# A change to a kernel

A Trainium2 kernel in raw Bass. Each change is traced through the code before it is run; then its result is given, and at the end why.

## The inputs

From the reference program:

~~~python
D_MODEL = 2048
BATCH = 1
SEQ = 256
DEPTH = 1
MIX_WIDTH = D_MODEL
DIFF_WIDTH = MIX_WIDTH // 2
MLA_WIDTH = MIX_WIDTH - DIFF_WIDTH
DIFF_HEAD_DIM = 64
DIFF_V_DIM = 2 * DIFF_HEAD_DIM
DIFF_HEADS = DIFF_WIDTH // DIFF_V_DIM
DIFF_ROT_DIM = DIFF_HEAD_DIM // 4
ROPE_THETA = 500000.0
LAMBDA_INIT_STD = 0.1
MLA_V_DIM = 128
MLA_HEADS = MLA_WIDTH // MLA_V_DIM
MLA_NOPE_DIM = 128
MLA_ROPE_DIM = 64
MLA_ROPE_THETA = 10000.0
Q_LORA_RANK = D_MODEL // 4
KV_LORA_RANK = D_MODEL // 8
D_FF = 4 * D_MODEL
Q_BLOCK = 128
NORM_EPS = 1e-6
N_MOD = 6
DIFF_Q_COLS = DIFF_HEADS * 2 * DIFF_HEAD_DIM
DIFF_K_COLS = DIFF_HEADS * 2 * DIFF_HEAD_DIM
DIFF_V_COLS = DIFF_HEADS * DIFF_V_DIM
IN_COLS = DIFF_Q_COLS + DIFF_K_COLS + DIFF_V_COLS + Q_LORA_RANK + KV_LORA_RANK + MLA_ROPE_DIM
FOX_HEADS = 8
FOX_HEAD_DIM = 128
FOX_WIDTH = FOX_HEADS * FOX_HEAD_DIM
NSA_HEADS = 8
NSA_KV_GROUPS = 2
NSA_HPG = NSA_HEADS // NSA_KV_GROUPS
NSA_QK_DIM = 192
NSA_V_DIM = 128
CMP_BLOCK = 32
def setup_inputs(seed=0):
    out = dict(first_inputs(seed))
    for name, value in second_inputs(seed + 1).items():
        if name != "x":
            out[name + "_2"] = value
    return out
def setup_inputs(seed=0):
    import zlib
    import numpy as np
    out = dict(_drawn_inputs(seed))
    spreads = {}
    factors = {'g_norm_mix': 8.0,
     'lambda_q1': 200.0,
     'lambda_k1': 64.0,
     'lambda_q2': 8.0,
     'lambda_k2': 8.0,
     'g_diff_sub': 6.597,
     'g_q_a': 8.0,
     'g_kv_a': 8.0,
     'g_norm_ffn': 3.283,
     'norm_attn_2': 5.527,
     'fox_f_bias_2': 64.0,
     'fox_q_gain_2': 8.0,
     'fox_k_gain_2': 8.0,
     'nsa_q_gain_2': 8.0,
     'nsa_kc_gain_2': 8.0,
     'nsa_ks_gain_2': 8.0,
     'nsa_kw_gain_2': 8.0,
     'cmp_pe_k_2': 8.0,
     'cmp_pe_v_2': 42.794,
     'norm_ffn_2': 4.033}
    for name, (base, spread) in spreads.items():
        noise = np.random.default_rng([zlib.crc32(name.encode()), seed]).standard_normal(out[name].shape)
        drawn = base * np.exp(spread * noise) if base else spread * noise
        out[name] = __import__('jax').numpy.asarray(drawn.astype(out[name].dtype))
    for name, factor in factors.items():
        out[name] = (out[name] * factor).astype(out[name].dtype)
    return out
~~~

## The kernel

This version passes the check below. Parts that the changes do not touch are left out, as marked.

~~~python
from contextlib import ExitStack
import numpy as np
import concourse.bass as bass
from concourse import mybir
F32 = mybir.dt.float32
F32R = mybir.dt.float32r
I32 = mybir.dt.int32
U8 = mybir.dt.uint8
ACT = mybir.ActivationFunctionType
ALU = mybir.AluOpType
AX = mybir.AxisListType.X
P = 128
D = 2048
KD = D // P
T = 256
NT = T // P
CW = 512
RING = 4
EPS = 1e-6
NEG = 1.0e30
HEADS = 8
# ... lines 22 to 25 left out
QH = 192
# ... lines 27 to 31 left out
FOX_W = 1024
# ... lines 33 to 38 left out
GROUPS, HPG = 2, 4
CMP, STRIDE, NB, HID = 32, 16, 15, 256
# ... lines 41 to 46 left out
GATE_M, GATE_F = 3, 5
FOX_FIRST, FOX_STEP = 5, 4
# ... lines 49 to 55 stand in the diff
CMP_SCORES = (26, 27, 28, 29)
CMP_LOADS = 10
# ... lines 58 to 64 left out
class At:
# ... lines 66 to 71 left out
    def slot(self, ring):
        assert self.m % ring == 0
        return self.k % ring
    def round(self, ring):
        return At(self.k // ring, self.m // ring, self.i)
    def val(self, d=0):
        return self.i * self.m + (self.k + d) if self.m else self.k + d
# ... lines 79 to 82 left out
        self.load = self.half = self.acc = 0
# ... lines 84 to 104 left out
def build(nc, A, out):
    ctx = ExitStack()
    with ctx:
        sems = {}
        def S(name):
            if name not in sems:
                sems[name] = ctx.enter_context(nc.semaphore(name))
            return sems[name]
# ... lines 113 to 117 left out
        vecA = sb("vecA", [P, P])
        vecB = sb("vecB", [P, 72])
        modT = sb("modT", [P, 96])
        gmod = sb("gmod", [P, 2 * KD])
        cT = sb("cT", [P, KD])
        stat = sb("stat", [P, 16])
        lamb = sb("lamb", [P, 12])
# ... lines 125 to 135 left out
        raw = sb("w_raw", [P, RING, 4, CW])
# ... lines 137 to 150 left out
        c_wide = place("c_wide", [P, KD, 32], F32, 44)
        ada_rows = [place(f"ada_rows{g}", [P, CW], F32, 46 + 2 * g) for g in range(2)]
        lams = place("lams", [P, 4, 64], F32, 40)
        rowsA = place("rowsA", [P, P], F32, 16)
        rowsB = place("rowsB", [96, P], F32, 16.5)
# ... lines 156 to 161 left out
        xs = place("xs", [P, NT, D], F32, 20)
# ... lines 163 to 177 left out
        q_rope = place("q_rope", [P, NT, CW], F32, 63)
# ... lines 179 to 258 left out
        acc = [ctx.enter_context(nc.psum_tensor(f"acc{b}", [P, NT, CW], F32)) for b in range(2)]
        tp_both = ctx.enter_context(nc.psum_tensor("tp", [P, 2, CW], F32))
        sc_both = ctx.enter_context(nc.psum_tensor("sc", [P, 2, CW], F32))
        tp = [tp_both[:, b, :] for b in range(2)]
        sc = [sc_both[:, b, :] for b in range(2)]
# ... lines 264 to 266 left out
        def down_order(size, s, last):
            seven = seven_pairs(size, last)
            eight = [p for p in range(2 * size) if p not in seven]
            order, before = [], (3, 1, 1, 2) if last else (3,) + (size - 2) * (1,)
# ... lines 271 to 278 left out
        row = {}
        at = 0
        for name, count in (("g_norm_ffn", KD), ("norm_attn_2", KD), ("norm_ffn_2", KD), ("g_q_a", 4), ("g_kv_a", 2),
                            ("g_diff_sub", 1), ("fox_q_gain_2", 1), ("fox_k_gain_2", 1)):
# ... lines 283 to 287 left out
        NROWS = at
        SMALL = 7 + len(row) + 4 + 4
# ... lines 290 to 293 left out
        def query_dest(k):
            if k < 4:
                return slice(0, P), qaT[:, 2 * k:2 * k + 2, :], lamb[:, 8:9]
            lo, h = 64 * ((k - 4) // 2), 2 * (k % 2)
            return slice(lo, lo + 64), qbT[lo:lo + 64, h:h + 2, :], lamb[lo:lo + 64, 9:10]
# ... lines 299 to 315 stand in the diff
        def head_at(g, lag):
            return HEAD_AT.index(g - lag) if g - lag in HEAD_AT else None
# ... lines 318 to 326 left out
        at = 0
        for nth, (kind, c) in enumerate(MERGE):
            merge_first[kind, c], merge_nth[kind, c] = at, nth
# ... lines 330 to 336 stand in the diff
                       if l % RING == L.slot(RING) and (not L.known() or l <= L.k))
            return L.round(RING).times(16).val(16 + 16 * more)
        hi_done, lo_done, half_used = S("hi_done"), S("lo_done"), S("half_used")
        acc_free = [S(f"acc_free{b}") for b in range(2)]
        tp_full = [S(f"tp_full{b}") for b in range(2)]
        tp_free = [S(f"tp_free{b}") for b in range(2)]
        class Ring:
            def __init__(self, sp):
                self.sp, self.last = sp, []
            def __call__(self, L, dst, src, freed_by, count):
                if len(self.last) == RING:
                    sem, value = self.last.pop(0)
                    self.sp.wait_ge(sem, value.val())
                self.last.append((freed_by, count))
                self.sp.dma_start(dst, src).then_inc(raw_loaded[L.slot(RING)], 16)
# ... lines 352 to 355 left out
        def load_chunk(ring, w, row0, col, width, nk, h, L, between=None):
# ... lines 357 to 363 left out
        def split_hi(act, h, L, j, dst, src):
            if j == 0:
                act.wait_ge(raw_loaded[L.slot(RING)], raw_there(L))
            if not h.known() or h.k >= RING:
                act.wait_ge(half_used, h.val(1 - RING))
            nc.scalar.activation(dst, src, ACT.Copy).then_inc(hi_done, 1)
        def split_lo(dve, h, dst, src, hi):
            dve.wait_ge(hi_done, h.val(1))
            nc.vector.tensor_tensor(dst, src, hi.bitcast(F32), ALU.subtract).then_inc(lo_done, 1)
        def half_places(h, L, j, k, width):
            return (w_hi[:, h.slot(RING), 0:k, 0:width], w_lo[:, h.slot(RING), 0:k, 0:width],
                    raw[:, L.slot(RING), 2 * j:2 * j + k, 0:width])
        def mac_after(nk, macs, at_end=False):
# ... lines 377 to 382 left out
        def act_halves(act, nk, width, h, L, after=None, where=(), done=0):
# ... lines 384 to 390 left out
        def dve_halves(dve, nk, width, h, L, after=None, where=(), mac=None, done=0):
# ... lines 392 to 403 left out
        def pe_half(pe, h, b, j, nk, width, st_hi, st_lo, lo_there=None):
# ... lines 405 to 425 left out
        def pe_halves(pe, nk, width, h, a, st_hi, st_lo, before=None, after=None, lo_there=None, first_tile=None, done=0):
# ... lines 427 to 448 left out
        def tp_wait(eng, use):
            eng.wait_ge(tp_full[use.slot(2)], use.round(2).val(1))
            return tp[use.slot(2)], tp_free[use.slot(2)]
        wide_full, wide_free = S("wide_full"), [S(f"wide_free{b}") for b in range(2)]
        def tail_bank(eng, use, u):
            if u % 4 < 2:
                return tp_wait(eng, At(use + 2 * (u // 4) + u % 4))
# ... lines 456 to 459 left out
        def _(sp):
            n = Counts()
            ring = Ring(sp)
            mac_done = S("mac_done")
            macs_so_far = 0
            def ada(m, L):
# ... lines 466 to 477 stand in the diff
                def chunk(c):
                    where = mac_after(nk, macs, macs_at_end and c.known() and c.k == 0)
                    def between(q, L):
                        here = [i for i, after in enumerate(where) if after == q]
# ... lines 482 to 491 left out
            def gate_bias(position, nth):
                group = ADA_ORDER[position]
                sp.wait_ge(S("gate_zero"), nth)
# ... lines 495 to 521 stand in the diff
            n.load += FIRST_LOADS
            n.half += FIRST_HALVES
            weights(A["w_out"][0], 4, KD, macs=4, macs_at_end=True)
# ... lines 525 to 534 left out
            def compress_load(q):
                L, done = At(n.load + 2 * q + 1), At(n.half + 4 * q + 4)
# ... lines 537 to 545 left out
            for kind, c in MERGE:
                w, col = {"gate_a": (w2, GA0), "gate_b": (w2, GB0), "up_a": (A["w_up_fox_2"][0], 0),
# ... lines 548 to 629 left out
        def _(act):
# ... lines 631 to 648 left out
            for name, (at, count) in row.items():
                src = A[name] if len(A[name].shape) == 1 else A[name][0]
                for k in range(1 if name[:4] != "nsa_" else 2):
# ... lines 652 to 658 left out
                    act.dma_start(d, v).then_inc(S("small_loaded"), 16)
                    small += 1
            for d, v in ((w2k[:], A["cmp_w2_k_2"][0].rearrange("(k p) n -> p k n", p=P)),
                         (w2v[:], A["cmp_w2_v_2"][0].rearrange("(k p) n -> p k n", p=P)),
                         (perow[:, 0:QH], A["cmp_pe_k_2"][0]), (perow[:, QH:QH + P], A["cmp_pe_v_2"][0])):
                act.dma_start(d, v).then_inc(S("small_loaded"), 16)
                small += 1
            assert small == SMALL
            act.wait_ge(S("x_loaded"), 16)
            def chunk_squares(tag, c, col=0):
                for t in range(NT):
                    k = col + 4 * t + c
                    last = nc.scalar.activation(sc[t][:], x[:, t, c * CW:(c + 1) * CW], ACT.Square,
                                                accum_out=sums[:, k:k + 1])
                link(last)
                act.sem_inc(S(tag + "_sumsq"), 1)
            def scaled(tag, chunks):
                for c in chunks:
                    cols = slice(c * CW, (c + 1) * CW)
# ... lines 678 to 684 left out
            def norm_under(tag, squares, made, piece):
                def after(j):
                    if j == 0:
                        nc.scalar.activation(stat[:, 15:16], ident[:, 0:1], ACT.Sqrt)
                    elif j == 1:
                        squares()
                        norm(tag)
                        act.wait_ge(S("mod_made"), made)
# ... lines 693 to 699 left out
            def modulated(tag, first_use, scale, shift):
# ... lines 701 to 734 left out
                    def after(j):
                        if c.known() and c.k == 0:
                            if first:
                                first(j)
                        elif j == min(1, nh - 1):
                            drain(c + -1)
                        elif j == 3 and late:
                            late(c + -1)
                        if c.known() and c.k in during:
                            during[c.k](j)
# ... lines 745 to 756 left out
            def copy_out(dst, nk, widths={}, rstd=None):
                nh, half0, acc0 = -(-nk // 2), n.half, n.acc
                def drain(c):
                    w = widths.get(c.k, CW) if c.known() else CW
                    act.wait_ge(half_used, c.times(nh, half0).val(nh))
# ... lines 762 to 765 left out
            def gained_hi(tag, first_use, gain0):
                def piece(p):
                    bank, _ = tp_wait(act, At(first_use + p))
# ... lines 769 to 774 left out
            for c in range(4):
# ... lines 776 to 801 stand in the diff
                    elif name == "w_in":
                        to = proj[:, t, col:col + width]
                    else:
                        to = q_rope[:, t, :] if name == "q_rope" else v_tok[:, t, P * col:P * col + CW]
                    nc.scalar.activation(to, acc[nth % 2][:, t, 0:width], ACT.Copy,
                                         scale=MLA_SCALE if name == "q_nope" else 1.0).then_inc(acc_free[nth % 2], 1)
            def heads_turned(u, dst, pair, scale):
                bank, free = tp_wait(act, At(use + u))
                nc.scalar.activation(dst[:, 2 * pair:2 * pair + 2, :].rearrange("p a b -> p (a b)"), bank[:], ACT.Copy,
                                     scale=scale).then_inc(free, 1)
            def latent_squares(lo, width, col, nth):
# ... lines 813 to 817 left out
                act.sem_inc(S("lat_squares"), 1)
            def latent_hi(u, k0, name):
                bank, _ = tp_wait(act, At(use + u))
# ... lines 821 to 825 left out
            def head_step(g):
                h = head_at(g, 4)
                if h is not None:
                    act.wait_ge(S("diff_max"), h + 1)
                    for c in range(2):
                        for t in range(NT):
                            k = 4 * h + 2 * c + t
                            last = nc.scalar.activation(pd[h % 2][:, c, t, :], sc[c][:, t * T:(t + 1) * T], ACT.Exp,
                                                        bias=mxs[:, k:k + 1], accum_out=sums[:, k:k + 1])
                    last.then_inc(S("diff_exp"), 1)
                h = head_at(g, 8)
                if h is not None:
                    bank, free = tp_wait(act, At(use + TURN_USE[h]))
                    if h >= 2:
                        tp_wait(act, At(use + VALUE_USE[h - 2]))
# ... lines 841 to 845 left out
            def head_squares(h):
# ... lines 847 to 851 left out
                act.sem_inc(S("o_squares"), 1)
            def head_std(part):
                act.wait_ge(S("o_var"), part + 1)
# ... lines 855 to 873 stand in the diff
                    heads_turned(g - 27, dkT, g - 29, 1.0)
# ... lines 875 to 898 left out
                    drained(g - 61)
# ... lines 900 to 913 stand in the diff
            nc.scalar.activation(krT[0][0:64, :], bank[0:64, T:2 * T], ACT.Copy)
# ... lines 915 to 939 left out
            for i in range(HEADS + 1):
                if i < HEADS:
                    act.wait_ge(S("mla_max"), i + 1)
                    for t in range(NT):
                        k = 2 * i + t
                        last = nc.scalar.activation(pm[i % 2][:, t, :], acc[(i + 1) % 2][:, 0, t * T:(t + 1) * T], ACT.Exp,
                                                    bias=mxs[:, 32 + k:33 + k], accum_out=sums[:, 32 + k:33 + k])
# ... lines 947 to 1026 left out
                    def after(j):
                        if j == 3:
                            final_squares(c)
                        elif j == 7:
                            mix2_squares(c)
                        elif j in (10, 12):
                            mix2_piece(2 * c + (j - 10) // 2)
# ... lines 1034 to 1142 left out
                def after(j):
                    fox_part(8 * (c - 1) + j)
                    raw_keys(8 * (c - 1) + j)
                    if c == 5:
                        heads_squared(j)
                    elif c == 6 and j >= 4:
                        oa_piece(j - 4)
# ... lines 1150 to 1380 left out
                    def after(k):
                        if s == 0:
                            if k == 5:
                                hidden_out(At(size - 1))
                        elif k < 3:
                            down_copies(2 * g, n.half - 4, n.acc - 2, k)
# ... lines 1387 to 1416 left out
        def _(dve):
# ... lines 1418 to 1438 left out
                def after(j):
                    if j == 0:
                        drain()
                    elif j == 1:
                        norm(tag, scale)
                        scaled(tag, range(2, 4))
                        piece(0)
                        piece(1)
                    else:
                        piece(j)
# ... lines 1449 to 1455 left out
            V.tensor_copy(c_wide[:], cT[:].unsqueeze(2).to_broadcast([P, KD, 32])).then_inc(S("front_made"), 1)
            macs_so_far = 0
            def mac(m, L):
                position, k = m.k // KD, At(m.k % KD, m.m, m.i)
                a = acc_ada[position]
                dve.wait_ge(raw_loaded[L.slot(RING)], raw_there(L))
# ... lines 1462 to 1465 left out
                if k.known() and k.k == 0 and position not in (GATE_M, GATE_F):
                    V.tensor_scalar(a[:], w, c_k, None, ALU.mult).then_inc(S("mac_done"), 1)
                else:
                    dve.wait_ge(S("mac_done"), m.val())
                    V.scalar_tensor_tensor(a[:], w, c_k, a[:], ALU.mult, ALU.add).then_inc(S("mac_done"), 1)
            def mod_column(g, use):
                bank, free = tp_wait(dve, At(use))
                link(V.tensor_tensor(modT[:, g * KD:(g + 1) * KD], bank[:, 0:KD], vecA[:, g * KD:(g + 1) * KD], ALU.add))
                dve.sem_inc(free, 1)
# ... lines 1475 to 1503 stand in the diff
                    link(V.tensor_tensor(lams[:, 2, :], lams[:, 2, :], lams[:, 3, :], ALU.mult))
                    V.tensor_reduce(lamb[:, 0:1], lams[:, 0, :], AX, ALU.add)
                    V.tensor_reduce(lamb[:, 1:2], lams[:, 2, :], AX, ALU.add).then_inc(S("lambda_dots"), 1)
                elif j == 7:
                    dve.wait_ge(S("lambda_exp"), 1)
                    dve.wait_ge(tp_free[0], 2)
# ... lines 1510 to 1515 left out
            def angles(q):
                turn = (0.25, 0.0)[q]
# ... lines 1518 to 1535 left out
            def modulated(tag, first_use):
                def piece(p):
                    u = At(first_use + p)
                    dve.wait_ge(tp_free[u.slot(2)], u.round(2).val(1))
                    split_sbuf(ttmp[p % 2][:], h_hi[:, 2 * p:2 * p + 2, :], h_lo[:, 2 * p:2 * p + 2, :],
                               S(tag + "_ready"))
                return piece
# ... lines 1543 to 1567 left out
                    def after(j):
                        if c.known() and c.k == 0:
                            if first:
                                first(j)
                        elif j == min(1, nh - 1):
                            drain(c + -1)
                        elif j == 3 and late:
                            late(c + -1)
                        if c.known() and c.k in during:
                            during[c.k](j)
# ... lines 1578 to 1614 left out
            def all_drained(name):
                for b in range(2):
                    dve.wait_ge(acc_free[b], 2 * ((n.acc + 1 - b) // 2))
                dve.sem_inc(S(name), 1)
# ... lines 1619 to 1629 left out
            def rope_part(nth):
                col = first_part(nth)[1]
                dve.wait_ge(acc_free[nth % 2], 2 * (nth // 2) + 2)
                rope(proj[:, :, col:col + CW].rearrange("p t (h d) -> p t h d", d=64), ROPE_D // 2, cosd, sind, 8, rt)
                dve.sem_inc(S("diff_roped"), 1)
# ... lines 1635 to 1647 stand in the diff
                V.tensor_scalar(stat[:, 2 * k:2 * k + 2], sums[:, 32 + 2 * k:34 + 2 * k], 1.0 / width, EPS,
# ... lines 1649 to 1676 left out
            def head_step(g):
# ... lines 1678 to 1697 left out
                if h is not None:
                    bank, free = tp_wait(dve, At(use + VALUE_USE[h]))
# ... lines 1700 to 1703 left out
                    at = At(use + VALUE_USE[h])
# ... lines 1705 to 1719 stand in the diff
                elif g in (16, 22, 38, 46):
# ... lines 1721 to 1739 left out
                elif g == 70:
                    dve.wait_ge(acc_free[0], 10)
                    rope(q_rope[:].rearrange("p t (h d) -> p t h d", d=ROPE_M), ROPE_M // 2, cosm, sinm, HEADS, rt2)
                    dve.sem_inc(S("mla_roped"), 1)
# ... lines 1744 to 1746 left out
                    V.memset(krT[1][0:64, :], 0.0).then_inc(S("mla_roped"), 1)
# ... lines 1748 to 1764 stand in the diff
            head_scaled(1)
            n.half += FIRST_HALVES
            n.load += FIRST_LOADS
# ... lines 1768 to 1889 left out
                    def after(j):
                        if j == 5:
                            gained(c)
                        elif j in (10, 12):
                            mix2_piece(2 * c + (j - 10) // 2)
# ... lines 1895 to 2070 left out
                def after(j):
                    fox_part(8 * (c - 1) + j)
                    raw_keys(8 * (c - 1) + j)
                    if c == 6 and j >= 4:
                        oa_piece(j - 4)
                        if j == 7:
                            for b in range(2):
                                dve.wait_ge(tp_free[b], uses_before(use + 5, b))
                            block_rows(0)
# ... lines 2080 to 2442 left out
                    def after(k):
                        if s == 0:
                            last_hidden(k)
                        else:
                            down_adds(2 * g, n.half, n.acc - 2, k)
# ... lines 2448 to 2488 left out
        def _(pe):
            n = Counts()
            MM, TR = nc.tensor.matmul, pe_transposes
            pe.wait_ge(S("tables_made"), 2)
# ... lines 2493 to 2502 stand in the diff
                pe.wait_ge(S("front_made"), g + 2)
                for i in range(4):
                    last = MM(bank[:, 4 * i:4 * i + 4], ada_rows[g][:, i * P:(i + 1) * P], ident[:, 0:P:32],
                              start=True, stop=True)
                return last
# ... lines 2508 to 2518 stand in the diff
                b = u.slot(2)
                pe.wait_ge(tp_free[b], u.round(2).val())
                pe.wait_ge(S("mac_done"), (g + 1) * KD)
# ... lines 2522 to 2524 left out
            def ada_part(g, use, k0):
                a, u = acc_ada[g], At(use)
                b = u.slot(2)
                if k0 == 0:
                    pe.wait_ge(tp_free[b], u.round(2).val())
                    pe.wait_ge(S("mac_done"), (g + 1) * KD)
                for k in range(k0, k0 + 4):
# ... lines 2532 to 2561 stand in the diff
                        pe.wait_ge(S(tag + f"_xs{t}"), p // 2 + 1)
                    TR(pe, At(first_use + p), grid(xs, 2 * p * P))
                def before(j):
                    if j == 0:
                        for p in range(3):
                            turn(p)
                    pe.wait_ge(S(tag + "_ready"), j + 1)
                def after(j):
                    if j + 3 < KD // 2:
                        turn(j + 3)
                return before, after
            def prepared(tag):
                return (lambda j: pe.wait_ge(S(tag + "_ready"), j + 1)), None
# ... lines 2575 to 2578 left out
            def turned_x(ready, first_use):
                def before(j):
                    u = At(first_use + j)
                    pe.wait_ge(tp_free[u.slot(2)], u.round(2).val(1))
                def after(j):
                    if j in (3, 4):
                        turn_x(ready, first_use, j + 3)
                return before, after
            def weights(chunks, nk, st_hi, st_lo, uniform=None, widths={}, first=(None, None), late=None, during={},
                        lo_there=None, first_tile=None, done=0):
                nh = -(-nk // 2)
                def chunk(c):
                    is_first = c.known() and c.k == 0
                    def after(j):
                        if is_first:
                            if first[1]:
                                first[1](j)
                        elif j == 1 and late:
                            late(c + -1)
                        if c.known() and c.k in during:
                            during[c.k](j)
                    before = first[0] if is_first else None
                    pe_halves(pe, nk, widths.get(c.k, CW) if c.known() else CW, c.times(nh, n.half), c + n.acc,
                              st_hi, st_lo, before, after, lo_there if is_first else None,
                              first_tile if c.known() and c.k == chunks - 1 else None, done if is_first else 0)
# ... lines 2604 to 2610 stand in the diff
                TR(pe, At(use + u), grid(proj, col))
            def head_step(g):
# ... lines 2613 to 2617 left out
                if h is not None:
# ... lines 2619 to 2621 left out
                    pe.wait_ge(tp_free[u.slot(2)], u.round(2).val(1))
                    pe.wait_ge(tp_free[at.slot(2)], at.round(2).val())
# ... lines 2624 to 2642 left out
            def first_step(g):
# ... lines 2644 to 2660 left out
            def turned_half(h, b, j, nk, c_h, c_l):
                pe.wait_ge(lo_done, h.val(1))
                slot = h.slot(RING)
                for head in range(4):
                    cols, dst = slice(head * P, (head + 1) * P), acc[b][:, head // 2, head % 2 * T:(head % 2 + 1) * T]
                    for kt in range(2 * j, 2 * j + 2):
                        for n_th, (w, moving) in enumerate(((w_hi, c_h), (w_lo, c_h), (w_hi, c_l))):
                            last = MM(dst, w[:, slot, kt - 2 * j, cols], moving[:, kt, :],
# ... lines 2669 to 2694 stand in the diff
            def tail_turn(u, blocks):
                if u % 4 < 2:
                    TR(pe, At(use + 2 * (u // 4) + u % 4), blocks)
# ... lines 2698 to 2815 left out
                def before(j):
                    if j in (0, HALF1 // P // 2 - 2):
                        pe.wait_ge(S("f_made"), ffc + (7 if j == 0 else 8))
# ... lines 2819 to 2901 left out
                def after(j):
                    fox_part(8 * (c - 1) + j)
                    raw_keys(8 * (c - 1) + j)
# ... lines 2905 to 3066 left out
                def before(j):
                    if j in (0, 4, 6):
                        wait_hidden(merged_use + {0: 4, 4: 6, 6: 8}[j])
                def after(j):
                    if j == 2:
                        turn_merged(3)
                return before, after
            def when_split(upto, halves, turn_last):
                def before(j):
                    if j in (0, halves - 2):
                        wait_hidden(upto - (2 if j == 0 else 0))
                def after(j):
                    if j == 3:
                        turn_last()
# ... lines 3081 to 3203 left out
~~~

## The check

Each version is built for the chip and then run in the instruction-level simulator with its race detector on. The run must end, and the outputs must be finite and agree with the reference within bounds. A version can fail by a data race, a semaphore race, a deadlock, NaN or inf, wrong values, a read of memory that it has not written, or a refusal by the build. The simulator fills memory that was never written with NaN and refuses most reads of bytes that still belong to an earlier tile.

## Change 1, to the kernel above

~~~diff
--- before.py
+++ after.py
@@ -49,7 +49,10 @@
 RAW_FIRST = 38
 FIRST = (("w_in", 0), ("w_in", 1024), ("w_in", 2048), ("w_in", 512), ("w_in", 1536), ("w_in", 3072), ("w_in", 2560),
          ("w_in", 3584), ("q_rope", 0), ("q_nope", 0), ("q_nope", 4), ("k_nope", 0), ("k_nope", 4), ("v", 0), ("v", 4))
-FIRST_MACS = ((0, 2, 3),) + 6 * ((0, 1, 2, 3),) + ((0, 1, 3), (0,), (), (), (), (0,), (), ())
+FIRST_MACS = 2 * ((2, 3),) + 6 * ((0, 1, 2, 3),) + ((0,), (0,), (0,), (), (0,), (), ())
+FIRST_ORDER = tuple((nth, j) for side in range(2) for nth in range(2) for j in range(4 * side, 4 * side + 4))
+FRONT_WEIGHTS = {0: (0, 0), 3: (0, 1), 8: (1, 0), 12: (1, 1)}
+FRONT_ADA = {0: (1,), 1: (1,), 2: (2,), 3: (1,), 4: (2,), 5: (1,), 6: (2,), 7: (5,)}
 FIRST_TILES = {"w_in": KD, "q_rope": 4, "q_nope": 4, "k_nope": 2, "v": 2}
 HEAD_AT = (30, 33, 36, 39, 53, 56, 59, 62)
 UNIT_FIRST, UNIT_STEP = 28, 2
@@ -299,17 +302,26 @@
         def fox_unit(g, lag):
             u, rest = divmod(g - FOX_FIRST - lag, FOX_STEP)
             return u if rest == 0 and 0 <= u < HEADS else None
-        first_half, first_load, first_mac, at, half = [], {}, {}, 0, 0
+        first_load, first_mac, ada_load = {}, {}, list(range(KD))
+        for at in range(KD + len(FRONT_WEIGHTS)):
+            if at in FRONT_WEIGHTS:
+                first_load[FRONT_WEIGHTS[at]] = at
+            else:
+                ada_load.append(KD + at)
+        at, first_at, first_end = KD + len(FRONT_WEIGHTS), {}, []
         for nth, (name, col) in enumerate(FIRST):
-            first_half.append(half)
-            half += FIRST_TILES[name] // 2
             for q in range(-(-FIRST_TILES[name] // 4)):
-                first_load[nth, q] = at
-                at += 1
+                if (nth, q) not in first_load:
+                    first_load[nth, q] = at
+                    at += 1
                 if q in FIRST_MACS[nth]:
                     first_mac[nth, q] = at
                     at += 1
-        FIRST_HALVES, FIRST_LOADS = half, at
+            for j in range(FIRST_TILES[name] // 2):
+                first_at[nth, j] = FIRST_ORDER.index((nth, j)) if nth < 2 else first_end[-1] + j
+            first_end.append(first_at[nth, FIRST_TILES[name] // 2 - 1] + 1)
+        FIRST_HALVES, FIRST_LOADS = first_end[-1], at
+        FIRST_RUN = FIRST_ORDER + tuple((nth, j) for nth in range(2, len(FIRST)) for j in range(FIRST_TILES[FIRST[nth][0]] // 2))
         def first_part(nth):
             name, col = FIRST[nth]
             return name, col, min(CW, IN1 - col) if name == "w_in" else CW, FIRST_TILES[name]
@@ -330,7 +342,7 @@
             at += MERGE_HALVES[kind]
         MERGE_ALL, MERGE_RUN = at, at + 2 * CMP_LOADS
         raw_loaded = [S(f"raw_loaded{r}") for r in range(RING)]
-        more_rows = {2 * KD + first_load[nth, 0]: FIRST_TILES[name] - 1 for nth, (name, col) in enumerate(FIRST)
+        more_rows = {KD + first_load[nth, 0]: FIRST_TILES[name] - 1 for nth, (name, col) in enumerate(FIRST)
                      if name != "w_in"}
         def raw_there(L):
             more = sum(count for l, count in more_rows.items()
@@ -466,12 +478,27 @@
                 group, k = ADA_ORDER[m.k // KD], At(m.k % KD, m.m, m.i)
                 src = A["w_ada"][0][bass.ds(k.times(P).val(), P), group * D:(group + 1) * D]
                 ring(L, raw[:, L.slot(RING)].rearrange("p a b -> p (a b)"), src, mac_done, m + 1)
-            def ada_loads(count):
-                nonlocal macs_so_far
-                for _ in range(count):
-                    ada(At(macs_so_far), At(n.load))
-                    n.load += 1
-                    macs_so_far += 1
+            def ada_side(m):
+                side, k = m // KD, m % KD
+                L, half = At(ada_load[m]), D // 2
+                src = A["w_ada"][0][k * P:(k + 1) * P, 0:2 * D].rearrange("p (s c) -> p s c", s=2)
+                ring(L, raw[:, L.slot(RING)].rearrange("p (s a) b -> p s (a b)", s=2),
+                     src[:, :, side * half:(side + 1) * half], mac_done, At(m + 1))
+            def first_weights(nth, q):
+                name, col, width, nk = first_part(nth)
+                L, k = At(n.load + first_load[nth, q]), min(4, nk - 4 * q)
+                done = At(n.half + first_at[nth, min(2 * q + 2, nk // 2) - 1] + 1)
+                if name == "w_in":
+                    src = A[name][0][CW * q:CW * q + P * k, col:col + width].rearrange("(k p) n -> p k n", p=P)
+                    ring(L, raw[:, L.slot(RING), 0:k, 0:width], src, lo_done, done)
+                    return
+                w, size, lo, count = {"q_rope": (A["w_q_b"], QH, P, HEADS), "q_nope": (A["w_q_b"], QH, 0, 4),
+                                      "k_nope": (A["w_kv_b"], T, 0, 4), "v": (A["w_kv_b"], T, P, 4)}[name]
+                src = w[0].rearrange("(k p) (h d) -> p k h d", p=P, d=size)[:, :, col:col + count, lo:lo + CW // count]
+                dst = raw[:, L.slot(RING), 0:k, :].rearrange("p k (h d) -> p k h d", h=count)
+                ring(L, dst[:, 0], src[:, 0], lo_done, done)
+                for row in range(1, k):
+                    sp.dma_start(dst[:, row], src[:, row]).then_inc(raw_loaded[L.slot(RING)], 16)
             def weights(w, chunks, nk, row0=0, col0=0, uniform=None, widths={}, macs=0, macs_at_end=False):
                 nonlocal macs_so_far
                 nh, nl = -(-nk // 2), -(-nk // 4) + macs
@@ -495,27 +522,24 @@
                 sp.dma_start(acc_ada[position][0:1, :],
                              A["b_ada"][0][group * D:(group + 1) * D].rearrange("(r c) -> r c", r=1)).then_inc(
                                  S("gate_bias"), 16)
-            ada_loads(RING)
+            for m in range(RING):
+                ada_side(m)
             sp.dma_start(x[:], A["x"][0].rearrange("(t p) d -> p t d", p=P)).then_inc(S("x_loaded"), 16)
-            ada_loads(2 * KD - RING)
+            for m in range(RING, KD):
+                ada_side(m)
+            n.load, macs_so_far = KD, KD
+            for at in range(KD + len(FRONT_WEIGHTS)):
+                if at in FRONT_WEIGHTS:
+                    first_weights(*FRONT_WEIGHTS[at])
+                else:
+                    ada_side(macs_so_far)
+                    macs_so_far += 1
             for nth in range(len(FIRST)):
-                if nth == 1:
+                if nth == 2:
                     gate_bias(GATE_M, 1)
-                name, col, width, nk = first_part(nth)
-                for q in range(-(-nk // 4)):
-                    L, k = At(n.load + first_load[nth, q]), min(4, nk - 4 * q)
-                    done = At(n.half + first_half[nth] + min(2 * q + 2, nk // 2))
-                    if name == "w_in":
-                        src = A[name][0][CW * q:CW * q + P * k, col:col + width].rearrange("(k p) n -> p k n", p=P)
-                        ring(L, raw[:, L.slot(RING), 0:k, 0:width], src, lo_done, done)
-                    else:
-                        w, size, lo, count = {"q_rope": (A["w_q_b"], QH, P, HEADS), "q_nope": (A["w_q_b"], QH, 0, 4),
-                                              "k_nope": (A["w_kv_b"], T, 0, 4), "v": (A["w_kv_b"], T, P, 4)}[name]
-                        src = w[0].rearrange("(k p) (h d) -> p k h d", p=P, d=size)[:, :, col:col + count, lo:lo + CW // count]
-                        dst = raw[:, L.slot(RING), 0:k, :].rearrange("p k (h d) -> p k h d", h=count)
-                        ring(L, dst[:, 0], src[:, 0], lo_done, done)
-                        for row in range(1, k):
-                            sp.dma_start(dst[:, row], src[:, row]).then_inc(raw_loaded[L.slot(RING)], 16)
+                for q in range(-(-FIRST_TILES[FIRST[nth][0]] // 4)):
+                    if (nth, q) not in FRONT_WEIGHTS.values():
+                        first_weights(nth, q)
                     if (nth, q) in first_mac:
                         ada(At(macs_so_far), At(n.load + first_mac[nth, q]))
                         macs_so_far += 1
@@ -776,26 +800,18 @@
                 chunk_squares("mix", c)
             norm("mix")
             scaled("mix", range(2, 4))
-            n.load = 2 * KD
+            n.load = KD
             use = 3
             w7 = {7: IN1 - 7 * CW}
             mix_piece = modulated("mix", use, gmod[:, 0:KD], modT[:, 0:KD])
             def first_mix(j):
-                if j < 2:
-                    if j == 0:
-                        act.wait_ge(S("mod_made"), 1)
-                    mix_piece(j)
-                elif j > 3:
-                    if j == 4:
-                        act.wait_ge(S("mod_made"), 2)
-                    mix_piece(j - 2)
-                    if j == KD // 2 - 1:
-                        mix_piece(j - 1)
-                        mix_piece(j)
+                if j % 4 == 0:
+                    act.wait_ge(S("mod_made"), 1 + j // 4)
+                mix_piece(j)
             use += 8
             def drained(nth):
                 name, col, width, nk = first_part(nth)
-                act.wait_ge(half_used, n.half + first_half[nth] + nk // 2)
+                act.wait_ge(half_used, n.half + first_end[nth])
                 for t in range(NT):
                     if name in ("q_nope", "k_nope"):
                         to = (qnT if name == "q_nope" else knT)[:, col + 2 * t:col + 2 * t + 2, :].rearrange("p a b -> p (a b)")
@@ -855,19 +871,20 @@
                 v, q = [w.rearrange("p (t h) -> p t h", t=NT)[:, :, 4 * part:4 * part + 4] for w in (rcp[:, 32:48], rcp[:, 48:64])]
                 nc.scalar.activation(q, v, ACT.Sqrt).then_inc(S("o_std"), 1)
             def first_step(g):
-                if g < 8:
-                    first_mix(g)
-                elif g in (12, 20, 28, 36, 44, 52, 60):
+                if g < 16 and FIRST_RUN[g][0] == 0:
+                    first_mix(FIRST_RUN[g][1])
+                if g in (14, 20, 28, 36, 44, 52, 60):
                     drained((g - 12) // 8)
+                elif g in (12, 13):
                     if g == 12:
                         act.wait_ge(S("angles_reduced"), 1)
                         nc.scalar.activation(cosm[:], angr[:, 0, :, 0:32], ACT.Sin)
                         nc.scalar.activation(cosd[:], angr[:, 0, :, 32:40], ACT.Sin)
                         nc.scalar.activation(sinm[:], angr[:, 1, :, 0:32], ACT.Sin)
                         nc.scalar.activation(sind[:], angr[:, 1, :, 32:40], ACT.Sin).then_inc(S("rope_tables"), 1)
-                elif g == 13:
-                    act.wait_ge(S("lambda_dots"), 1)
-                    nc.scalar.activation(lamb[:, 2:4], lamb[:, 0:2], ACT.Exp).then_inc(S("lambda_exp"), 1)
+                    else:
+                        act.wait_ge(S("lambda_dots"), 1)
+                        nc.scalar.activation(lamb[:, 2:4], lamb[:, 0:2], ACT.Exp).then_inc(S("lambda_exp"), 1)
                 elif g in (22, 23):
                     heads_turned(g - 22, dqT, g - 22, DIFF_SCALE)
                 elif g in (29, 30):
@@ -900,14 +917,12 @@
                 if g == 60:
                     latent_hi(18, 2, "g_q_a")
                 head_step(g)
-            for nth in range(len(FIRST)):
-                name, col, width, nk = first_part(nth)
-                for j in range(nk // 2):
-                    g = first_half[nth] + j
-                    h, L = At(n.half + g), At(n.load + first_load[nth, j // 2])
-                    hi, lo, src = half_places(h, L, j % 2, 2, width)
-                    split_hi(act, h, L, j % 2, hi, src)
-                    first_step(g)
+            for g, (nth, j) in enumerate(FIRST_RUN):
+                width = first_part(nth)[2]
+                h, L = At(n.half + g), At(n.load + first_load[nth, j // 2])
+                hi, lo, src = half_places(h, L, j % 2, 2, width)
+                split_hi(act, h, L, j % 2, hi, src)
+                first_step(g)
             drained(13)
             drained(14)
             bank, free = tail_bank(act, use + 28, 0)
@@ -1475,29 +1490,34 @@
             def norm_scale(k, m, g):
                 link(V.scalar_tensor_tensor(gmod[:, k * KD:(k + 1) * KD], modT[:, m:m + KD], 1.0, g, ALU.add, ALU.mult))
                 dve.sem_inc(S("mod_made"), 1)
-            def rows_out(g):
-                dve.wait_ge(S("mac_done"), (g + 1) * KD)
-                V.tensor_copy(ada_rows[g][:], acc[1][:, g, :]).then_inc(S("front_made"), 1)
-            def by_quarter(cols):
-                return cols.rearrange("p (j i) -> p i j", j=4)
-            def add_bias(g, bank):
-                link(V.tensor_tensor(by_quarter(modT[:, g * KD:(g + 1) * KD]), bank[:, 0:KD].rearrange("p (i j) -> p i j", i=4),
-                                     by_quarter(vecA[:, g * KD:(g + 1) * KD]), ALU.add))
+            def rows_out(side):
+                dve.wait_ge(S("mac_done"), (side + 1) * KD)
+                V.tensor_copy(ada_rows[side][:], sc[side]).then_inc(S("front_made"), 1)
+            def side_made(side):
+                rows_out(side)
+                if side:
+                    dve.wait_ge(S("scale_sums"), 1)
+                    bank, free = sc[0], None
+                else:
+                    bank, free = tp_wait(dve, At(1))
+                sums_of = bank[:, 0:KD].rearrange("p (i s j) -> p s i j", s=2, j=2)
+                for g in range(2):
+                    cols = slice(g * KD + 8 * side, g * KD + 8 * side + 8)
+                    to, bias = [v[:, cols].rearrange("p (j i) -> p i j", j=2) for v in (modT, vecA)]
+                    link(V.tensor_tensor(to, sums_of[:, g], bias, ALU.add))
+                if free:
+                    dve.sem_inc(free, 1)
+                cols = slice(8 * side, 8 * side + 8)
+                link(V.scalar_tensor_tensor(gmod[:, cols], modT[:, KD + 8 * side:KD + 8 * side + 8], 1.0,
+                                            vecA[:, 112 + 8 * side:120 + 8 * side], ALU.add, ALU.mult))
+                dve.sem_inc(S("mod_made"), 1)
             norm("mix")
             scaled("mix", range(2, 4))
-            rows_out(0)
-            bank, free = tp_wait(dve, At(1))
-            add_bias(0, bank)
-            dve.sem_inc(free, 1)
             bank, free = tp_wait(dve, At(2))
             V.tensor_copy(vecB[:, 0:NROWS], bank[:, 0:NROWS]).then_inc(free, 1)
-            rows_out(1)
+            side_made(0)
             macs_so_far = 2 * KD
-            n.load = 2 * KD
-            dve.wait_ge(S("scale_sums"), 1)
-            add_bias(1, sc[0])
-            link(V.scalar_tensor_tensor(gmod[:, 0:KD], modT[:, KD:2 * KD], 1.0, vecA[:, 112:128], ALU.add, ALU.mult))
-            dve.sem_inc(S("mod_made"), 2)
+            n.load = KD
             def lambdas(j):
                 if j == 3:
                     link(V.tensor_tensor(lams[:, 0, :], lams[:, 0, :], lams[:, 1, :], ALU.mult))
@@ -1635,13 +1655,7 @@
             use = 3
             mix_piece = modulated("mix", use)
             def first_mix(j):
-                if j < 2:
-                    mix_piece(j)
-                elif j > 3:
-                    mix_piece(j - 2)
-                    if j == KD // 2 - 1:
-                        mix_piece(j - 1)
-                        mix_piece(j)
+                mix_piece(j)
             use += 8
             def latent_variance(k, width):
                 dve.wait_ge(S("lat_squares"), k + 1)
@@ -1705,15 +1719,15 @@
                     dve.wait_ge(free, at.round(2).val(1))
                     dve.sem_inc(S("diff_o"), 1)
             def first_step(g):
-                if g < 8:
-                    first_mix(g)
-                elif g == 8:
+                if g < 16 and FIRST_RUN[g][0] == 0:
+                    first_mix(FIRST_RUN[g][1])
+                elif g == 4:
                     positions()
-                elif g in (9, 10):
-                    angles(g - 9)
-                    if g == 10:
+                elif g in (5, 6):
+                    angles(g - 5)
+                    if g == 6:
                         dve.sem_inc(S("angles_reduced"), 1)
-                elif g == 11:
+                elif g == 7:
                     lambdas(3)
                 elif g == 15:
                     lambdas(7)
@@ -1748,17 +1762,17 @@
                 head_step(g)
                 if g == 69:
                     latent_lo(24, 4, "g_kv_a", 3)
-            for nth in range(len(FIRST)):
+            for g, (nth, j) in enumerate(FIRST_RUN):
                 name, col, width, nk = first_part(nth)
-                for j in range(nk // 2):
-                    g = first_half[nth] + j
-                    h, L = At(n.half + g), At(n.load + first_load[nth, j // 2])
-                    hi, lo, src = half_places(h, L, j % 2, 2, width)
-                    split_lo(dve, h, lo, src, hi)
-                    first_step(g)
-                    if (j % 2 == 1 or nk == 2) and (nth, j // 2) in first_mac:
-                        mac(At(macs_so_far), At(n.load + first_mac[nth, j // 2]))
-                        macs_so_far += 1
+                if g == 8:
+                    side_made(1)
+                h, L = At(n.half + g), At(n.load + first_load[nth, j // 2])
+                hi, lo, src = half_places(h, L, j % 2, 2, width)
+                split_lo(dve, h, lo, src, hi)
+                first_step(g)
+                if (j % 2 == 1 or nk == 2) and (nth, j // 2) in first_mac:
+                    mac(At(macs_so_far), At(n.load + first_mac[nth, j // 2]))
+                    macs_so_far += 1
             first_use = use
             head_variance(1)
             use += 28
@@ -2493,10 +2507,10 @@
             pe.wait_ge(S("rowsA_loaded"), 48)
             TR(pe, At(0), [((slice(0, P), slice(0, P)), rowsA[:])])
             def ada_mac(m):
-                g, k = m // KD, m % KD
-                pe.wait_ge(raw_loaded[m % RING], 16 * (m // RING) + 16)
+                side, k, L = m // KD, m % KD, ada_load[m]
+                pe.wait_ge(raw_loaded[L % RING], 16 * (L // RING) + 16)
                 for j in range(4):
-                    last = MM(acc[1][32 * j:32 * j + 32, g, :], c_wide[:, k, :], raw[:, m % RING, j, :],
+                    last = MM(sc[side][32 * j:32 * j + 32, :], c_wide[:, k, :], raw[:, L % RING, j, :],
                               start=k == 0, stop=k == KD - 1)
                 last.then_inc(S("mac_done"), 1)
             def ada_columns(g, bank):
@@ -2508,11 +2522,10 @@
             pe.wait_ge(S("front_made"), 1)
             for m in range(KD):
                 ada_mac(m)
+                if m == 10:
+                    pe.wait_ge(S("small_loaded"), 16 * SMALL)
+                    TR(pe, At(2), [((slice(0, P), slice(0, NROWS)), rowsB[0:NROWS, :])])
             ada_columns(0, tp[1]).then_inc(tp_full[1], 1)
-            for m in range(KD, KD + 5):
-                ada_mac(m)
-            pe.wait_ge(S("small_loaded"), 16 * SMALL)
-            TR(pe, At(2), [((slice(0, P), slice(0, NROWS)), rowsB[0:NROWS, :])])
             pe.wait_ge(S("tables_made"), 4)
             def ada_sum(g, use):
                 a, u = acc_ada[g], At(use)
@@ -2532,30 +2545,9 @@
                     last = MM(tp[b][:, k:k + 1], a[:, k * P:(k + 1) * P], ones[:, 0:1], start=True, stop=True)
                 if k0 == KD - 4:
                     last.then_inc(tp_full[b], 1)
-            def scale_columns():
-                for m in range(KD + 8, 2 * KD):
-                    ada_mac(m)
-                ada_columns(1, sc[0]).then_inc(S("scale_sums"), 1)
             def grid(src, col):
                 return [((slice(0, P), slice(kk * T + t * P, kk * T + (t + 1) * P)),
                          src[:, t, col + kk * P:col + (kk + 1) * P]) for kk in range(2) for t in range(NT)]
-            def modulated(tag, first_use):
-                def turn(p):
-                    for t in range(NT):
-                        pe.wait_ge(S(tag + f"_xs{t}"), p // 2 + 1)
-                    TR(pe, At(first_use + p), grid(xs, 2 * p * P))
-                def before(j):
-                    if j == 0:
-                        for m in range(KD + 5, KD + 8):
-                            ada_mac(m)
-                        for p in range(2):
-                            turn(p)
-                        scale_columns()
-                    pe.wait_ge(S(tag + "_ready"), j + 1)
-                def after(j):
-                    if j + 2 < KD // 2:
-                        turn(j + 2)
-                return before, after
             def modulated_ahead(tag, first_use):
                 def turn(p):
                     for t in range(NT):
@@ -2604,7 +2596,16 @@
                 chunk_loop(pe, chunks, chunks if uniform is None else uniform, chunk)
                 n.half += nh * chunks
                 n.acc += chunks
-            mix_before, mix_after = modulated("mix", 3)
+            def mix_turn(p):
+                for t in range(NT):
+                    pe.wait_ge(S(f"mix_xs{t}"), p // 2 + 1)
+                TR(pe, At(3 + p), grid(xs, 2 * p * P))
+            macs_so_far = KD
+            def ada_macs(count):
+                nonlocal macs_so_far
+                for _ in range(count):
+                    ada_mac(macs_so_far)
+                    macs_so_far += 1
             use = 11
             def turn_heads(u, col, part):
                 pe.wait_ge(S("diff_roped"), part)
@@ -2669,26 +2670,31 @@
                                       start=kt == 0 and n_th == 0 and head % 2 == 0,
                                       stop=kt == nk - 1 and n_th == 2 and head % 2 == 1)
                 last.then_inc(half_used, 1)
-            for nth in range(len(FIRST)):
+            mix_turn(1)
+            mix_turn(0)
+            ada_macs(1)
+            for g, (nth, j) in enumerate(FIRST_RUN):
                 name, col, width, nk = first_part(nth)
                 st_hi, st_lo = ((h_hi, h_lo) if name == "w_in" else (c_hi, c_lo) if name[0] == "q" else
                                 (c_hi[:, 4:6, :], c_lo[:, 4:6, :]))
-                if nth >= 2:
+                if nth >= 2 and j == 0:
                     pe.wait_ge(acc_free[nth % 2], 2 * (nth // 2))
-                for j in range(nk // 2):
-                    g = first_half[nth] + j
-                    if nth == 0:
-                        mix_before(j)
-                    elif g in (64, 65, 70):
-                        u = At(use + {64: 17, 65: 18, 70: 24}[g])
-                        pe.wait_ge(tp_free[u.slot(2)], u.round(2).val(1))
-                    if name in ("q_nope", "k_nope"):
-                        turned_half(At(n.half + g), nth % 2, j, nk, st_hi, st_lo)
-                    else:
-                        pe_half(pe, At(n.half + g), nth % 2, j, nk, width, st_hi, st_lo)
-                    if nth == 0:
-                        mix_after(j)
-                    first_step(g)
+                if nth == 0:
+                    pe.wait_ge(S("mix_ready"), j + 1)
+                elif g in (64, 65, 70):
+                    u = At(use + {64: 17, 65: 18, 70: 24}[g])
+                    pe.wait_ge(tp_free[u.slot(2)], u.round(2).val(1))
+                if name in ("q_nope", "k_nope"):
+                    turned_half(At(n.half + g), nth % 2, j, nk, st_hi, st_lo)
+                else:
+                    pe_half(pe, At(n.half + g), nth % 2, j, nk, width, st_hi, st_lo)
+                if nth == 0 and j < 6:
+                    mix_turn(j + 2)
+                if g < 8:
+                    ada_macs(FRONT_ADA[g][0])
+                    if g == 7:
+                        ada_columns(1, sc[0]).then_inc(S("scale_sums"), 1)
+                first_step(g)
             n.half += FIRST_HALVES
             n.acc += len(FIRST)
             use += 28
~~~

### Trace

1. Hunks in order.
- Constants: `FIRST_MACS` redistributed; new `FIRST_ORDER`, `FRONT_WEIGHTS`, `FRONT_ADA`.
- Indices: `first_load`, `ada_load`, `first_at`, `first_end`, `FIRST_RUN`; `more_rows` is based on KD rather than 2*KD.
- SP: `ada_side` loads half of groups 0 and 1 into one `raw` slot; `first_weights` is factored out; four weight loads are interleaved with the second sixteen ada loads; `gate_bias` moves to nth 2.
- ACT: `n.load = KD`, simpler `first_mix`, `drained` by `first_end`, moved steps, loop over `FIRST_RUN`.
- DVE: `rows_out` reads `sc[side]` instead of `acc[1][:, g, :]`; `side_made` replaces the bias lines; `positions`, `angles`, `lambdas(3)` move earlier; `side_made(1)` comes at g 8.
- PE: `ada_mac` accumulates in `sc[side]`; transpose At(2) moves to m 10; `mix_turn`, `ada_macs`, and `ada_columns(1, sc[0])` at g 7.

2. Load numbering. Loads 0..15 are ada m = 0..15. Positions 0, 3, 8, 12 of the next twenty are weights, so `ada_load[16]` = 17, 18, 20, ..., and the last is 16+19 = 35. The next `at` is 20, so load 16+20 = 36 follows. SP calls `ring` in that same order, with `n.load = KD` on SP, ACT and DVE. `ada_mac` waits for `16 * (L // RING) + 16`; m 16 has L 17, slot 1, value 80, which is the fifth load of slot 1. The extra rows of `more_rows` come only later. The numbering closes. The mac counts also agree: the old `FIRST_MACS` held 3+24+3+1+1 = 32 and the new holds 4+24+4 = 32.

3. Does the ring lock up with PE? PE runs `ada_macs(1)` and then `FRONT_ADA` 1,1,2,1,2,1,2,5, in all 16. Position 4 needs position 0 released at lo_done 2; it is consumed after g 1, whose weights are split by then. Position 7 needs lo_done 4, consumed after g 3. Position 8 (for g 4) needs the mac of position 4, done after g 1. Position 12 (for g 6) needs lo_done 6 of position 8's... that is the wrong pairing: position 12 reuses position 8's slot, whose `done` is `first_at[1,1] + 1` = 6, met by DVE at g 5. Position 16 needs lo_done 8, met at g 7, and is consumed after PE's g 7. Position 19 needs the mac of position 15, in that same burst. No cycle appears.

4. Do `mod_made` and `scale_sums` lock up? At g 7 PE calls `ada_columns(1, sc[0])`, which waits `front_made` 3. DVE gives that in `side_made(1)` at g 8, after `mac_done` 32, before its own split of g 8. DVE's splits up to g 7 need hi_done 8, and ACT's h 7 needs half_used 4, which PE's g 3 supplies. ACT then waits in `first_mix(4)` for `mod_made` 2, which `side_made(1)` supplies. The order closes.

5. tp uses. At(2) is now issued at m 10 and At(1) after m 15; they are different banks, slots 0 and 1. `mix_turn(1)` is At(4), slot 0, third use; `mix_turn(0)` is At(3), slot 1, second use. DVE copies At(2), then frees At(1) in `side_made(0)`. Turn j+2 is issued after part j, whose `mix_ready` follows the reading of piece j. Reversing 1 and 0 keeps each bank's own sequence, so this closes.

6. Layout. `ada_columns` writes `bank[:, 4 * i:4 * i + 4]`, column 4i + j with j = 2s + a. `"p (i s j) -> p s i j"` reads the same. The target index 8*side + 4a + i is the model column side*1024 + a*512 + i*128, matching the halves that `ada_side` loads. Output start partitions 0, 32, 64, 96 and 512 fp32 columns fit one bank, so each operand is legal.

7. Who else uses `sc` while the new accumulation is open? PE now writes `MM(sc[side][32*j:32*j + 32, :], ..., start=k == 0, stop=k == KD - 1)` for m = 0..15 on sc[0], all 128 partitions and 512 columns. The unchanged ACT helper writes there too:
`last = nc.scalar.activation(sc[t][:], x[:, t, c * CW:(c + 1) * CW], ACT.Square, ...)` with t = 0 and 1, called by `chunk_squares("mix", c)` in `for c in range(4)`. Its output is only a dump, but it covers the whole bank sc[0] on every call.

8. Is anything ordering the two? ACT's printed wait before the squares is `act.wait_ge(S("x_loaded"), 16)`. SP issues x after the first four `ada_side` loads, so x arrives while later macs are still being fed. PE's printed waits are `tables_made` 2, `rowsA_loaded` 48, `front_made` 1, then per mac only `raw_loaded`; `small_loaded` comes at m 10. `front_made` 1 comes from DVE's `c_wide` copy, which stands before `norm("mix")` in DVE's stream. ACT has no printed wait on `mac_done` and PE none on `mix_sumsq` in this stretch.

9. Could a later wait cover it? PE does wait `mix_xs0` and `mix_xs1` in `mix_turn`, and those follow ACT's and DVE's norm. But `mix_turn(1)` comes after all sixteen macs of side 0 and `ada_columns(0, tp[1])`. So it orders sc[1] (m 16..31) and the later `ada_columns(1, sc[0])` after the squares, while sc[0] for m 0..15 stays unprotected. The removed code accumulated in `acc[1]`, which the squares do not touch, and wrote `sc[0]` only after the turns' waits. The protection did not travel with the move.

10. Consequence. PE and ACT write the same bytes of sc[0] with no semaphore between them. The Trainium skill's page on PSUM states that two engines on one bank and quadrant at once collide, writes included, and that the hardware does not arbitrate. An ACT write between two macs would also replace the partial sums, which the next non-start matmul adds onto; the modulation would then be wrong as well. DVE's `V.tensor_copy(ada_rows[side][:], sc[side])` waits only on `mac_done` 16, so its read is not printed as ordered with ACT's squares either.

11. Remaining places. `acc[1]` is now free for nth 1, as the new order needs. `drained(0)` at g 14 waits half_used 12, since (0,7) is index 11; `drained(1)` at g 20 waits 16. The moved `positions` and `angles` may share SBUF with the front buffers; their bodies and places are left out, so nothing rests on them.

12. Weighing. Ring order, counts and waits hold, so no deadlock is forecast. The fault met first is the unordered pair of writes on sc[0], between PE's macs 0..15 and ACT's `chunk_squares`. It happens in the first part of the kernel, before any output could be compared, and it is missing an order on every schedule. Damaged scale and shift sums would come behind it. The remaining doubt is a wait inside the left-out lines ahead of `c_wide` or in ACT's preamble, but neither stands where it could order ACT's squares after the macs. The forecast is a data race, a PSUM bank conflict among them.

Verdict before the run: it fails with a data race (chance of passing: 6 in 100).

### Result

The version failed with a data race.

~~~text
PsumBankConflict: PSUM bank conflict (core 0): Activation WRITE(sc) and the earlier PE WRITE(sc) both use PSUM bank 6, partitions 0-31, and nothing orders them: the earlier instruction is PE instruction #18 and engine Activation is only synchronized with PE instructions through #1.
Prior Instruction I-8521 :  PE Matmult wait:S[raw_loaded0]>=32 out=[dt.float32@sc_set:[[1024, 32], [1, 512]]] in=[dt.float32@w_raw_set:[[8192, 128], [1, 512]], dt.float32@c_wide_set+128:[[512, 128], [1, 32]]] start_tensor_calc=False stop_tensor_calc=False tile_size=(128, 32) tile_position=(0, 0) 
Current Instruction I-1442 : ACT Activation wait:S[x_loaded]>=16 out=[dt.float32@sc_set:[[1024, 128], [1, 512]], dt.float32@sums_set:[[64, 128], [1, 1]]] in=[dt.float32@x_residual_set:[[4096, 128], [1, 512]], 0, 1, 0] func=ActivationFunctionType.Square 
~~~

## Trying a fix

Steps 7 to 9 found it: the message's PSUM bank 6 is `sc[0]`, written by PE's `ada_mac` and by ACT's `chunk_squares` dump, ordered by neither. `acc[1]`, vacated by the change, can take the "mix" dump without making PE wait.

~~~diff
--- before.py
+++ after.py
@@ -693,5 +693,5 @@
                 for t in range(NT):
                     k = col + 4 * t + c
-                    last = nc.scalar.activation(sc[t][:], x[:, t, c * CW:(c + 1) * CW], ACT.Square,
+                    last = nc.scalar.activation(acc[1][:, t, :] if tag == "mix" else sc[t][:], x[:, t, c * CW:(c + 1) * CW], ACT.Square,
                                                 accum_out=sums[:, k:k + 1])
                 link(last)
~~~

The squares no longer touch `sc`. PE first writes `acc[1]` for `(1, 0)` at g 4, after its `mix_xs` waits and the `lo_done` chain, which passes through ACT's later splits, so that reuse is ordered. No count or space changes. The risk is a second fault hidden so far: `c_wide` now lives through g 7 while `positions` and `angles` come earlier, and their places are left out. A pass is likelier than not. Chance of passing: 77 in 100.

The patched version passed the check.

The pass confirms that moving the "mix" dump cures this race under the check, and that the moved `positions` and `angles` left no fault that the check sees; the patched version was not run on a chip. The doubt over left-out places is settled only to that extent. The patch adds no wait and keeps the whole change.

## Why change 1 failed

The deciding rule, from the message, is that two engines' accesses to one PSUM bank in the same 32-partition quadrant need an order, unread dumps included. The Trainium skill's PSUM page says that colliding ScalarE writes are mostly dropped, with error 1004; a chip would meet that where the two overlap, and wrong sums where a dump lands between two macs of one accumulation. Before the change the macs ran in `acc[1]`, and `scale_columns` wrote `sc[0]` only after the turns' waits.

The trace in hindsight. The forecast was right. Steps 7 to 9 decided it: the shared `sc[0]`, the missing wait, and `mix_turn(1)` coming only after sixteen macs. Step 3's remark "that is the wrong pairing" is a slip: position 12 does reuse position 8's slot, released at `lo_done` 6, as the step then says. The recounts hold: 32 macs, `ada_load` 17 to 35, `raw_loaded` 80 for m 16, `lo_done` 2, 4, 6 and 8, and `half_used` 12 and 16.

The result settles step 12's doubt: no unseen wait orders ACT past PE instruction #1. Step 12 weighed only an order that puts the squares after the macs; a wait on ACT's squares ahead of `c_wide` would have put the macs after them. The message rules that out too, since PE's write came first and nothing orders the two. Step 10's remark on DVE's copy rested on the left-out body of `norm`. The damaged sums it feared go with the same cause. The ring order and `side_made` waits of steps 3 and 4 hold in the patched version, and its pass answers step 11's doubt about the moved `positions` and `angles` as far as the check goes.

To carry over. When an accumulation moves to another PSUM bank, list every other access to that bank in the same 32-partition quadrants, reads and outputs that nobody reads included. Then find what orders each one against the first matmul as well as the last.
